# A change to a kernel

A Trainium2 kernel in Tile. Each change is traced through the code before it is run; then its result is given, and at the end why.

## The inputs

From the reference program:

~~~python
D_MODEL = 1024
BATCH = 1
SEQ = 512
DEPTH = 1
GRID_W = 64
CTX_LEN = 256
SSD_HEAD_DIM = 64
SSD_INNER = D_MODEL
SSD_HEADS = SSD_INNER // SSD_HEAD_DIM
SSD_GROUPS = 4
SSD_STATE = 128
SSD_CHUNK = 128
D_CONV = 5
SSD_NORM_EPS = 1e-5
XBC_W = SSD_INNER + 2 * SSD_GROUPS * SSD_STATE
POOL_W = D_MODEL // 2
POOL_WINDOWS = (2, 4, 8, 16)
POOL_GROUPS = len(POOL_WINDOWS)
POOL_GW = POOL_W // POOL_GROUPS
GMLP_W = D_MODEL // 2
GMLP_GROUPS = 4
GMLP_GW = GMLP_W // GMLP_GROUPS
GMLP_CHUNK = 128
LN_EPS = 1e-5
N_BRANCH = 3
MOE_GROUPS = 4
EXPERTS_PER_GROUP = 4
N_EXPERTS = MOE_GROUPS * EXPERTS_PER_GROUP
MOE_TOP_K = 2
D_EXPERT = D_MODEL // 2
RMS_EPS = 1e-6
OFF_Z = 0
OFF_XBC = OFF_Z + SSD_INNER
OFF_DT = OFF_XBC + XBC_W
OFF_POOL = OFF_DT + 2 * SSD_HEADS
OFF_GMLP = OFF_POOL + POOL_W
OFF_GATE = OFF_GMLP + 2 * GMLP_W
PROJ_W = OFF_GATE + N_BRANCH * D_MODEL
kernel_name = 'hybrid_ssd_pool_gmlp_hmoe_dit'
F32 = jnp.float32
~~~

The reference program's inputs, by name, type and shape:

~~~text
x: float32 [1, 512, 1024]
c: float32 [1, 1024]
ctx: float32 [1, 256, 1024]
c_ctx: float32 [1024]
w_mod: float32 [1, 1024, 6144]
b_mod: float32 [1, 6144]
g_norm1: float32 [1, 1024]
g_norm2: float32 [1, 1024]
w_in: float32 [1, 1024, 7712]
conv_w: float32 [1, 5, 2048]
conv_b: float32 [1, 2048]
dt_bias: float32 [1, 2, 16]
a_log: float32 [1, 2, 16]
d_skip: float32 [1, 16]
ssd_norm_g: float32 [1, 1024]
pool_w: float32 [1, 4, 128, 128]
pool_scale: float32 [1, 512]
gmlp_ln_g: float32 [1, 512]
gmlp_ln_b: float32 [1, 512]
gmlp_ws: float32 [1, 4, 128, 128]
gmlp_bs: float32 [1, 4, 128]
w_br_ssd: float32 [1, 1024, 1024]
w_br_pool: float32 [1, 512, 1024]
w_br_gmlp: float32 [1, 512, 1024]
w_o: float32 [1, 1024, 1024]
w_rg: float32 [1, 1024, 4]
b_rg: float32 [1, 4]
w_re: float32 [1, 1024, 16]
b_re: float32 [1, 16]
w_e_in: float32 [1, 16, 1024, 1024]
w_e_out: float32 [1, 16, 512, 1024]
g_final: float32 [1024]
~~~

## The kernel

This version passes the check below. Parts that the changes do not touch are left out, as marked.

~~~python
from contextlib import ExitStack, nullcontext
import concourse.bass as bass
import concourse.tile as tile
from concourse import mybir
from concourse._compat import with_exitstack
FT = mybir.dt.float32
FR = mybir.dt.float32r
BF = mybir.dt.bfloat16
I32 = mybir.dt.int32
AF = mybir.ActivationFunctionType
OP = mybir.AluOpType
PSUM = bass.MemoryType.PSUM
DRAM = bass.MemoryType.DRAM
D = 1024
L = 512
LC = 256
KD = 8
NH = 16
NG = 4
NS = 128
HD = 64
NX = 16
DE = 512
OFF_XBC = 1024
OFF_DT = 3072
OFF_POOL = 3104
OFF_GMLP = 3616
OFF_GATE = 4640
PW = 7712
GW = 64
WINDOWS = (2, 4, 8, 16)
CW = 2 + LC + 2 + L + 2
NOV = 7
def dap(t, off, ap):
    return bass.AP(tensor=t.tensor, offset=t.offset + off, ap=ap)
@with_exitstack
def backbone_kernel(ctx: ExitStack, tc: tile.TileContext, x, c, ctxt, c_ctx, w_mod, b_mod, g_norm1,
# ... lines 38 to 41 left out
    V, S, G, T = nc.vector, nc.scalar, nc.gpsimd, nc.tensor
    def probe(name, t):
        if dbg is not None and name in dbg:
            nc.sync.dma_start(dbg[name], t)
    def pool(name, bufs=1, space=None, side="left"):
        kw = {"space": space} if space else {"reuse_waits": "tile"}
        return tc.tile_pool(name=name, bufs=bufs, **({"side": side} if space is None else {}), **kw)
    cst = ctx.enter_context(pool("cst"))
    drp = ctx.enter_context(pool("drp", space=DRAM))
    eod = drp.tile([2 * L, D], FT)
    rawp = ctx.enter_context(pool("rawp", 4))
    hip = ctx.enter_context(pool("hip", 3))
# ... lines 54 to 56 left out
    tmp = ctx.enter_context(pool("tmp", 3, PSUM))
    small = ctx.enter_context(pool("small", 2))
    def pacc(shape=None):
        return acc.tile(shape or [128, 512], FT, tag="acc", name="pacc")
    def ptmp(shape=None, dt=FT):
        return tmp.tile(shape or [128, 512], dt, tag="tmp", name="ptmp")
    more_hl = []
    nsplit = [0]
    lo_eng = [V]
    def split(raw, n, after=None):
        nsplit[0] += 1
        hp_, lp_ = more_hl if more_hl and nsplit[0] % 4 == 0 else (hip, lop)
        hi = hp_.tile([128, 1024], FR, tag="hi", name="hi")
        lo = lp_.tile([128, 1024], FR, tag="lo", name="lo")
        S.activation(hi[:, :n], raw[:, :n], AF.Copy)
        with tc.issue_after(after.ins) if after else nullcontext():
            lo_eng[0].tensor_tensor(lo[:, :n], raw[:, :n], hi[:, :n].bitcast(FT), op=OP.subtract)
        return hi, lo
    def unit(ap, k, n):
        raw = rawp.tile([128, 1024], FT, tag="raw", name="raw")
        nc.sync.dma_start(raw[:, :k * n].rearrange("p (k n) -> p k n", k=k), ap)
        hi, lo = split(raw, k * n)
        return (hi[:, :k * n].rearrange("p (k n) -> p k n", k=k),
                lo[:, :k * n].rearrange("p (k n) -> p k n", k=k))
    def cols(w, width, k0, k, c0, n):
        return dap(w, k0 * 128 * width + c0, [[width, 128], [128 * width, k], [1, n]])
    def mm3(ps, sh, sl, mh, ml, first, last):
        T.matmul(ps, lhsT=sh, rhs=mh, start=first, stop=False)
        T.matmul(ps, lhsT=sh, rhs=ml, start=False, stop=False)
        T.matmul(ps, lhsT=sl, rhs=mh, start=False, stop=last)
    def rsqrt(outt, ss, n, eps, sl):
        a, y, t = (small.tile([128, 8], FT, tag=f"rs{i}", name=f"rs{i}")[:, sl] for i in range(3))
        V.tensor_scalar(a, ss, 1.0 / n, eps, op0=OP.mult, op1=OP.add)
        S.activation(y, a, AF.Sqrt)
        V.reciprocal(y, y)
        V.tensor_tensor(t, y, y, op=OP.mult)
        V.tensor_tensor(t, t, a, op=OP.mult)
        V.tensor_scalar(t, t, -0.5, 1.5, op0=OP.mult, op1=OP.add)
        V.tensor_tensor(outt, y, t, op=OP.mult)
    def late_rows(stack, rd):
        ap_ = stack.enter_context(pool("lrow"))
        oner = ap_.tile([128, 4], FR)
        V.tensor_copy(oner, ones[:, 0:4])
        def block(b):
            a = ap_.tile([128, D], FT, tag="lacc", name="lacc")
            G.memset(a, 0.0)
            nc.sync.dma_start(a[0:1], dap(b_mod, (2 + b) * D, [[D, 1], [1, D]]))
            for k in range(KD):
                raw = rawp.tile([128, 1024], FT, tag="raw", name="raw")
                nc.sync.dma_start(raw, dap(w_mod, k * 128 * 6144 + (2 + b) * D, [[6144, 128], [1, D]]))
                V.scalar_tensor_tensor(a, raw, sc[:, k:k + 1], a, op0=OP.mult, op1=OP.add)
            hi, lo = split(a, D)
            r = ap_.tile([1, D], FT, name="lr", tag="lr")
            if b == 2:
                gn = ap_.tile([1, D], FT, name="gn2")
                nc.sync.dma_start(gn, dap(g_norm2, 0, [[D, 1], [1, D]]))
            for h in range(2):
                cs = slice(h * 512, (h + 1) * 512)
                pr = ptmp([4, 512])
                T.matmul(pr, lhsT=oner, rhs=hi[:, cs], start=True, stop=False)
                T.matmul(pr, lhsT=oner, rhs=lo[:, cs], start=False, stop=True)
                if b == 2:
                    V.scalar_tensor_tensor(r[:, cs], pr[0:1], 1.0, gn[:, cs], op0=OP.add, op1=OP.mult)
                else:
                    S.activation(r[:, cs], pr[0:1], AF.Copy)
            nc.sync.dma_start(rd[b:b + 1], r)
        return block
    def late_phase(dump):
        mgh, mgl, rowd = dump["mgh"], dump["mgl"], dump["rowd"]
        yp_, hcp = dump["yp_"], dump["hcp"]
        fin = ctx.enter_context(pool("fin"))
        x1 = fin.tile([128, 4, D], FT)
        g2b = fin.tile([128, D], FT)
        more_hl.extend(ctx.enter_context(pool(n)) for n in ("hip2", "lop2"))
        rt = ctx.enter_context(pool("rt"))
        h2d = drp.tile([L, D], FT)
        p6 = ExitStack()
        xp = p6.enter_context(pool("xp2", 2))
        oh = rt.tile([128, 4, 2, 16], FT)
        mb = rt.tile([128, 4, 16], BF)
        rk = rt.tile([128, 4, 16], FT)
        aux = rt.tile([128, 4, 16, 2], FR)
        wsp = rt.tile([128, 4, 16, 2], FR)
        ust = rt.tile([128, 128], BF)
        V.tensor_scalar(ust, jp, 0.0, None, op0=OP.is_gt)
        onb = rt.tile([128, 128], BF)
        V.memset(onb, 1.0)
        thr = rt.tile([128, 4, 4], FT)
# ... lines 145 to 147 left out
        iot = rt.tile([128, 128], FT)
        G.iota(iot, pattern=[[1, 128]], base=-10000, channel_multiplier=0, allow_small_or_imprecise_dtypes=True)
        tb = rt.tile([128, 4, 2], FT)
# ... lines 151 to 154 left out
        off2 = rt.tile([128, 2], FT)
        G.memset(off2[:, 0:1], 1024.0)
        G.memset(off2[:, 1:2], 2048.0)
        V.tensor_copy(aux[:, :, :, 0], tb[:, :, 0:1].to_broadcast([128, 4, 16]))
        g1b = xp.tile([128, D], FT, name="g1b", bufs=1)
        sh2b = xp.tile([128, D], FT, name="sh2b", bufs=1)
        gs2b = xp.tile([128, D], FT, name="gs2b", bufs=1)
        for i, r in enumerate((g1b, sh2b, gs2b, g2b)):
            nc.sync.dma_start(r, dap(rowd, i * D, [[0, 128], [1, D]]))
        mcol = rt.tile([128, 2, KD], FT)
        for i in range(2):
            G.dma_start(mcol[:, i], dap(rowd, (1 + i) * D, [[1, 128], [128, KD]]))
        wrs = rt.tile([128, KD, 20], FT)
# ... lines 168 to 172 left out
        brs = rt.tile([128, 20], FT)
        V.tensor_tensor(brs, pb, brt, op=OP.add)
        s2 = rt.tile([128, 4, 2], FT)
        s3 = rt.tile([128, 4], FT)
        r2 = rt.tile([128, 4], FT)
        lgh = rt.tile([128, 4, 20], FT)
        lg = rt.tile([128, 4, 20], FT)
        h2 = [xp.tile([128, D], FT, name=f"h2{t}", bufs=1) for t in range(4)]
        junk = xp.tile([128, 512], BF, name="junk", bufs=1)
        def evac(t, h, po):
            cs = slice(h * 512, (h + 1) * 512)
            m = h2[t][:, cs]
            V.tensor_tensor(m, po, g1b[:, cs], op=OP.mult)
            V.tensor_tensor(x1[:, t, cs], x1[:, t, cs], m, op=OP.add)
            G.tensor_tensor(m, x1[:, t, cs], gs2b[:, cs], op=OP.mult)
            pt = ptmp([128, 4, 128])
            ht = xp.tile([128, 4, 128], FT, tag="ht", name="ht")
            for k in range(4):
                T.transpose(pt[:, k], x1[:, t, (h * 4 + k) * 128:(h * 4 + k + 1) * 128], ident)
            S.activation(ht, pt, AF.Copy)
            S.activation(junk, x1[:, t, cs], AF.Square, accum_out=s2[:, t, h:h + 1])
            pl = ptmp([128, 20])
            for k in range(4):
                T.matmul(pl, lhsT=ht[:, k], rhs=wrs[:, h * 4 + k], start=k == 0, stop=k == 3)
            if h == 0:
                S.activation(lgh[:, t], pl, AF.Copy)
                return
            V.tensor_tensor(lgh[:, t], lgh[:, t], pl, op=OP.add)
            V.tensor_tensor(s3[:, t:t + 1], s2[:, t, 0:1], s2[:, t, 1:2], op=OP.add)
            r = r2[:, t:t + 1]
            rsqrt(r, s3[:, t:t + 1], D, 1e-6, slice(t, t + 1))
            V.scalar_tensor_tensor(lg[:, t], lgh[:, t], r, brs, op0=OP.mult, op1=OP.add)
            m = h2[t][:, 0:512]
            S.activation(m, m, AF.Copy, scale=r)
            G.tensor_tensor(m, m, sh2b[:, 0:512], op=OP.add)
            m = h2[t][:, 512:D]
            V.scalar_tensor_tensor(m, m, r, sh2b[:, 512:D], op0=OP.mult, op1=OP.add)
            nc.sync.dma_start(h2d[t * 128:(t + 1) * 128], h2[t])
        def wo_unit(u, h):
            return unit(cols(w_o, D, u * 2, 2, h * 512, 512), 2, 512)
        def wo_mm(po, t, u, w):
            ts = slice(t * 128, (t + 1) * 128)
            for kk in range(2):
                k = u * 2 + kk
                mm3(po, mgh[:, k, ts], mgl[:, k, ts], w[0][:, kk], w[1][:, kk], k == 0, k == KD - 1)
        po = [pacc() for _ in range(4)]
        for u in range(4):
            w = wo_unit(u, 0)
# ... lines 221 to 236 left out
    def route(lg, oh, mb, rk, aux, wsp, ust, onb, thr, tb):
        AX = mybir.AxisListType.X
        def sm(shape, name):
            return small.tile([128] + shape, FT, tag=name, name=name, bufs=1)
        def b4(v):
            return v.unsqueeze(3).to_broadcast([128, 4, 4, 4])
# ... lines 243 to 247 left out
        V.tensor_reduce(r, c, axis=AX, op=OP.add)
        r5 = r.rearrange("p (t s) j -> p t s j", t=4)
# ... lines 250 to 263 left out
        def weights():
# ... lines 265 to 280 left out
            V.tensor_copy(wsp[:, :, :, 0], vv[:, :, 0])
            V.tensor_tensor(wsp[:, :, :, 1], vv[:, :, 0], wsp[:, :, :, 0].bitcast(FT), op=OP.subtract)
            probe("wt", wt)
        return weights
    def moe(q):
        rt, fin = q["rt"], q["fin"]
        rk, aux, wsp, iot, h2d, off2 = (q[n] for n in ("rk", "aux", "wsp", "iot", "h2d", "off2"))
        x1, g2b = q["x1"], q["g2b"]
        mb, oh, onb = q["mb"], q["oh"], q["onb"]
        raw2 = ctx.enter_context(pool("raw2", 14, side="right"))
        raw3 = ctx.enter_context(pool("raw3", side="right"))
        mp = ctx.enter_context(pool("mp"))
        xg4 = q["yp_"].tile([128, 4, D], FT, tag="y", name="xg4")
        xg = [xg4[:, i] for i in range(2)]
        G.memset(xg4[:, 0:2], 0.0)
        xhl = q["hcp"].tile([128, 4, KD, 128], FR, tag="h", name="xhl")
# ... lines 297 to 299 left out
        ring = [xg4[:, 2], xg4[:, 3]] + [raw3.tile([128, D], FT, name=f"r{i}") for i in range(7)]
        w1rows = w_e_in.rearrange("a e k n -> (a e k) n")
        w2rows = w_e_out.rearrange("a e k n -> (a e k) n")
        nraw = [0]
        chain = [None]
        def munit(e, k, out_w, widx):
            rows = w2rows if out_w else w1rows
            if widx is None:
                n = nraw[0] % 27
                nraw[0] += 1
                if n < 18:
                    p_, tag = (raw2, "raw2") if n < 14 else (rawp, "raw")
                    raw = p_.tile([128, 1024], FT, tag=tag, name=tag)
                else:
                    raw = ring[n - 18]
                r0 = e * (DE if out_w else D) + k * 128
                nc.sync.dma_start(raw, rows[r0:r0 + 128])
            else:
                raw = rawp.tile([128, 1024], FT, tag="raw", name="raw")
                c0 = k + (KD if out_w else 0)
                G.indirect_dma_start(out=raw, out_offset=None, in_=rows,
                                     in_offset=bass.IndirectOffsetOnAxis(ap=widx[:, c0:c0 + 1], axis=0))
            return split(raw, 1024, chain[0] if widx is None and nraw[0] <= 4 else None)
        def x_t(xgt):
            for h in range(2):
                pt = ptmp([128, 4, 128])
                for k in range(4):
                    T.transpose(pt[:, k], xgt[:, (h * 4 + k) * 128:(h * 4 + k + 1) * 128], ident)
                S.activation(xh[:, h * 4:h * 4 + 4], pt, AF.Copy)
                V.tensor_tensor(xl[:, h * 4:h * 4 + 4], pt, xh[:, h * 4:h * 4 + 4].bitcast(FT), op=OP.subtract)
        def e_in(e, widx=None):
            pg = [pacc(), pacc()]
            for k in range(KD):
                wh, wl = munit(e, k, False, widx)
                for h in range(2):
                    cs = slice(h * 512, (h + 1) * 512)
                    mm3(pg[h], xh[:, k], xl[:, k], wh[:, cs], wl[:, cs], k == 0, k == KD - 1)
            hid = mp.tile([128, 512], FT, tag="hid", name="hid")
            S.activation(hid, pg[0], AF.Silu)
            V.tensor_tensor(hid, hid, pg[1], op=OP.mult)
            return hid
        def hid_t(hid):
            pt = ptmp([128, 4, 128])
            for k in range(4):
                T.transpose(pt[:, k], hid[:, k * 128:(k + 1) * 128], ident)
            S.activation(hh, pt, AF.Copy)
            return hh, hl, V.tensor_tensor(hl, pt, hh.bitcast(FT), op=OP.subtract)
        def e_out(e, hhl, widx=None, w=None, halves=None):
            po = [pacc(), pacc()]
            if halves and w is None:
# ... lines 350 to 360 left out
            return po
        def scatter(eo, idx):
            return G.indirect_dma_start(out=eod[:, :], out_offset=bass.IndirectOffsetOnAxis(ap=idx, axis=0),
                                        in_=eo, in_offset=None, bounds_check=2 * L - 1, oob_is_err=False)
        def store(po, wcol, idx):
            eo = mp.tile([128, D], FT, tag="eo", name="eo")
            for h in range(2):
                cs = slice(h * 512, (h + 1) * 512)
                S.activation(eo[:, cs], po[h], AF.Copy, scale=wcol)
                G.tensor_tensor(eo[:, cs], eo[:, cs], g2b[:, cs], op=OP.mult)
            return scatter(eo, idx)
        idx = rt.tile([128, 2, NX], I32, name="idx")
        toki, rowi = idx[:, 0], idx[:, 1]
        wsl = rt.tile([128, NX], FT, name="wsl")
        def slots(e0, e1, w=None):
            px = ptmp([128, 2, 2, 2])
            for e in range(e0, e1):
                if e not in sels:
                    sels[e] = sel2[e % 2]
                    sel_i[e] = V.tensor_tensor(sels[e], iot[:, None, :].to_broadcast([128, 4, 128]),
                                    rk[:, :, e:e + 1].to_broadcast([128, 4, 128]), op=OP.is_equal)
                for n, what in enumerate((aux, wsp)):
                    if w is None or w == n:
                        for t in range(4):
                            T.matmul(px[:, n, e - e0], lhsT=sels[e][:, t], rhs=what[:, t, e], start=t == 0,
                                     stop=t == 3)
            es = slice(e0, e1)
            if w != 1:
                chain[0] = V.tensor_tensor(idx[:, :, es].rearrange("p a e -> p e a"), px[:, 0, :e1 - e0],
                                off2[:, None, :].to_broadcast([128, e1 - e0, 2]), op=OP.add)
            if w != 0:
                V.tensor_reduce(wsl[:, es], px[:, 1, :e1 - e0], axis=mybir.AxisListType.X, op=OP.add)
        sels, sel_i = {}, {}
        def gather(dst, idx):
            G.indirect_dma_start(out=dst, out_offset=None, in_=h2d[:, :],
                                 in_offset=bass.IndirectOffsetOnAxis(ap=idx, axis=0),
                                 bounds_check=L - 1, oob_is_err=False)
        for e in range(2):
            slots(e, e + 1, 0)
            gather(xg[e], toki[:, e:e + 1])
        with tc.issue_after(sel_i[1].ins):
            q["weights"]()
        for t in ring[2:]:
            V.tensor_copy(t[:, 0:1], xg[1][:, 0:1])
        x_t(xg[0])
        own = {}
        def own_rows(e):
            q_ = mp.tile([128, L], FT, tag="eg", name="tokens")
            tokf = rt.tile([128, 1], FT, name=f"tokf{e}")
            G.iota(q_, pattern=[[1, L]], base=0, channel_multiplier=0, allow_small_or_imprecise_dtypes=True)
            V.tensor_copy(tokf, toki[:, e:e + 1])
            sel = raw2.tile([128, L], FR, tag="raw2", name="own")
            V.tensor_scalar(sel, q_, tokf, None, op0=OP.is_equal)
            eh = raw2.tile([128, D], FR, tag="raw2", name="eh")
            el = raw2.tile([128, D], FR, tag="raw2", name="el")
            def half(h, po):
                cs = slice(h * 512, (h + 1) * 512)
                eg = mp.tile([128, 512], FT, tag="eg", name="eg")
                V.scalar_tensor_tensor(eg, po, wsl[:, e:e + 1], g2b[:, cs], op0=OP.mult, op1=OP.mult)
                S.activation(eh[:, cs], eg, AF.Copy)
                V.tensor_tensor(el[:, cs], eg, eh[:, cs].bitcast(FT), op=OP.subtract)
            def add(pt, t, cs, first):
                ts = slice(t * 128, (t + 1) * 128)
                T.matmul(pt, lhsT=sel[:, ts], rhs=eh[:, cs], start=first, stop=False)
                T.matmul(pt, lhsT=sel[:, ts], rhs=el[:, cs], start=False, stop=not first)
# ... lines 426 to 429 left out
        cnt, nov, inc, bas = (rt.tile([128, NX], FT, name=f"ov{i}") for i in range(4))
        V.tensor_copy(cnt, pc_)
        V.tensor_scalar(nov, cnt, 128.0, None, op0=OP.is_gt)
# ... lines 433 to 438 left out
        V.tensor_tensor(bas, inc, nov, op=OP.subtract)
        tot = rt.tile([1, 1], I32, name="tot")
        V.tensor_copy(tot, inc[0:1, 15:16])
        scat = []
        last = NX - 1
        hid = [None] * NX
        def out_step(e):
            sc_ = store(e_out(e, hid[e]), wsl[:, e:e + 1], rowi[:, e:e + 1])
            for o in scat:
                tc.declare_no_dep(sc_.ins, o.ins, reason="rows of other slots")
            scat.append(sc_)
        for e in range(last + 1):
            hid[e] = e_in(e)
            if e == 0:
                slots(0, 2, 1)
                slots(2, 4)
            if 1 < e + 2 < NX:
                gather(xg[e % 2], toki[:, e + 2:e + 3])
            if 2 * e + 4 < NX:
                slots(2 * e + 4, 2 * e + 6)
            if e < last:
                x_t(xg[(e + 1) % 2])
            if 0 < e < last:
                out_step(e - 1)
            hid[e] = hid_t(hid[e])
            if e == last - 1:
                own[e] = own_rows(e)
                e_out(e, hid[e], halves=own[e][1])
        sf = rt.tile([128, 4, 2], FT, name="sf")
        sv = rt.tile([128, 4], FT, name="sv")
        rf = rt.tile([128, 4], FT, name="rf")
        pre = rt.tile([128, 1], FT, name="pre")
        def add_rows(engs, after={}):
            for t in range(4):
                ev = [raw2.tile([128, D], FT, tag="raw2", name="ev") for _ in range(2)]
                for j in range(2):
                    nc.sync.dma_start(ev[j], dap(eod, (t * 256 + j) * D, [[2 * D, 128], [1, D]]))
                for j in range(2):
                    with tc.issue_after(after[engs[t]].ins) if engs[t] in after else nullcontext():
                        engs[t].tensor_tensor(x1[:, t], x1[:, t], ev[j], op=OP.add)
        def finish(t0, t1):
            rsqrt(rf[:, t0:t1], sv[:, t0:t1], D, 1e-6, slice(t0, t1))
            for t in range(t0, t1):
                o = raw2.tile([128, D], FT, tag="raw2", name="o")
                V.scalar_tensor_tensor(o, x1[:, t], rf[:, t:t + 1], gfb, op0=OP.mult, op1=OP.mult)
                nc.sync.dma_start(out[0, t * 128:(t + 1) * 128], o)
# ... lines 485 to 487 left out
        gfb = raw2.tile([128, D], FT, tag="raw2", name="gfb")
        nc.sync.dma_start(gfb, dap(g_final, 0, [[0, 128], [1, D]]))
        e_out(last, hid[last], w=w, halves=own[last][1])
        tc.keep_in_program_order(S.activation(pre, onb[:, 0:1], AF.Sqrt))
        for t in range(4):
            for h in range(2):
# ... lines 494 to 498 left out
                q_ = mp.tile([128, 512], FT, tag="hid", name="sq")
# ... lines 500 to 503 left out
        with tc.If(more > 0):
            zt = raw2.tile([128, D], FT, tag="raw2", name="zt")
# ... lines 506 to 508 left out
            it = rt.tile([128, 1], FT, name="it")
            V.memset(it, 0.0)
            i16 = rt.tile([128, NX], FT, name="i16")
            G.iota(i16, pattern=[[1, NX]], base=0, channel_multiplier=0, allow_small_or_imprecise_dtypes=True)
            wof = rt.tile([128, 12], FT, name="wof")
# ... lines 514 to 517 left out
            with tc.For_i(0, more, 1):
                ox = rt.tile([128, NX], FT, name="ox")
                oy = rt.tile([128, NX], FT, name="oy")
                o1 = rt.tile([128, 4], FT, name="o1")
# ... lines 522 to 527 left out
                rc = rt.tile([128, 4], FT, name="rc")
                au = rt.tile([128, 4, 4], FR, name="au")
                jj = rt.tile([128, 4, 16], FT, name="jj")
# ... lines 531 to 536 left out
                js = rt.tile([128, 4], FT, name="js")
# ... lines 538 to 546 left out
                ow = rt.tile([128, 1], FT, name="ow")
                ti = rt.tile([128, 2], I32, name="oti")
                V.tensor_tensor(ti, px[:, 0:2], off2, op=OP.add)
                V.tensor_reduce(ow, px[:, 2:4], axis=mybir.AxisListType.X, op=OP.add)
                wf = rt.tile([128, 12], FT, name="wf")
                wi = rt.tile([128, 12], I32, name="wi")
# ... lines 553 to 560 left out
            for t in range(4):
                q_ = raw2.tile([128, D], FT, tag="raw2", name="sq")
                S.activation(q_, x1[:, t], AF.Square, accum_out=sv[:, t:t + 1])
            finish(0, 4)
    jp = cst.tile([128, 128], I32)
    G.iota(jp, pattern=[[1, 128]], base=0, channel_multiplier=-1)
    ident = cst.tile([128, 128], FT)
    V.tensor_scalar(ident, jp, 0.0, None, op0=OP.is_equal)
    mge = cst.tile([128, 128], FT)
    V.tensor_scalar(mge, jp, 0.0, None, op0=OP.is_ge)
    mle = cst.tile([128, 128], FT)
    V.tensor_scalar(mle, jp, 0.0, None, op0=OP.is_le)
    ones = cst.tile([128, 128], FT)
    V.memset(ones, 1.0)
    prow = rawp.tile([128, 1024], FT, tag="raw", name="prow")[:, :128]
# ... lines 576 to 584 left out
    crow = rawp.tile([128, 1024], FT, tag="raw", name="crow")[:80, :128]
# ... lines 586 to 589 left out
    pcol = cst.tile([128, 208], FT)
    V.tensor_copy(pcol[:, :76], pp0[:, :76])
    V.tensor_copy(pcol[:, 128:208], pp0[:, 128:208])
    sc = cst.tile([128, 16], FT)
    S.activation(sc, pcol[:, 0:16], AF.Silu)
    bsc1 = cst.tile([128, 8], FT)
    V.tensor_scalar(bsc1, pcol[:, 32:40], 1.0, None, op0=OP.add)
    dtb = cst.tile([128, 32], FT)
    G.dma_start(dtb, dap(dt_bias, 0, [[0, 128], [1, 32]]))
    aneg = cst.tile([128, 32], FT)
    G.dma_start(aneg, dap(a_log, 0, [[0, 128], [1, 32]]))
    dsk = cst.tile([128, 16], FT)
    G.dma_start(dsk, dap(d_skip, 0, [[0, 128], [1, 16]]))
    brt = cst.tile([128, 20], FT)
    G.dma_start(brt[:, 0:4], dap(b_rg, 0, [[0, 128], [1, 4]]))
    G.dma_start(brt[:, 4:20], dap(b_re, 0, [[0, 128], [1, 16]]))
    wrt = cst.tile([128, KD, 20], FT)
# ... lines 607 to 609 left out
    hcp = ctx.enter_context(pool("hcp"))
    hC = hcp.tile([128, 2, KD, LC], FR, tag="h", name="hC")
    hCh, hCl = hC[:, 0], hC[:, 1]
    htp = ph.enter_context(pool("htp"))
    hTh = htp.tile([128, KD, L], FR)
    hTl = htp.tile([128, KD, L], FR)
    gs = cst.tile([128, KD, 2], FT)
    sh = cst.tile([128, KD, 2], FT)
    cs4 = cst.tile([128, KD, 4], FR)
# ... lines 619 to 621 left out
    sel4 = cst.tile([4, 2], FT)
    V.tensor_tensor(sel4, ident[0:4, 0:2], ident[0:4, 2:4], op=OP.add)
    with ExitStack() as p1:
        xp = p1.enter_context(pool("xp"))
        f1p = p1.enter_context(pool("f1p", 2))
        xt = {}
        ss = cst.tile([128, 6], FT)
        rstd = cst.tile([128, 6], FT)
        def load_x(t):
            xi = xp.tile([128, D], FT, name=f"x{t}")
            src, off = (ctxt, t) if t < 2 else (x, t - 2)
            nc.sync.dma_start(xi, dap(src, off * 128 * D, [[D, 128], [1, D]]))
            xt[t] = xi
            sq = f1p.tile([128, D], FT, tag="sq", name="sq", bufs=1)
            S.activation(sq, xi, AF.Square, accum_out=ss[:, t:t + 1])
        def norm_x(t0, t1):
            rsqrt(rstd[:, t0:t1], ss[:, t0:t1], D, 1e-6, slice(t0, t1))
            for t in range(t0, t1):
                V.tensor_scalar(xt[t], xt[t], rstd[:, t:t + 1], None, op0=OP.mult)
        for hf in range(2):
            pm = [ptmp([4, 512]) for _ in range(2)]
            for k in range(KD):
                raw = rawp.tile([128, 1024], FT, tag="raw", name="raw")
# ... lines 645 to 659 left out
            mrow = f1p.tile([4, 2, 512], FT, tag="mrow", name="mrow")
# ... lines 661 to 667 left out
            def bc(c0):
                return pcol[:, c0 + hf * 4:c0 + hf * 4 + 4].unsqueeze(2).to_broadcast([128, 4, 2])
# ... lines 670 to 672 left out
            for j in range(hf * 4, hf * 4 + 4):
                for dst_h, dst_l, ts, q in ((hTh, hTl, range(2, 6), 0), (hCh, hCl, range(2), 1)):
# ... lines 675 to 678 left out
                    f = f1p.tile([128, 512], FT, tag="f", name="f")
# ... lines 680 to 682 left out
                    V.tensor_tensor(dst_l[:, j, :], f[:, :n], dst_h[:, j, :].bitcast(FT), op=OP.subtract)
    yp_ = ctx.enter_context(pool("yp", side="right"))
    ytok = yp_.tile([128, 4, D], FT, tag="y", name="ytok")
    sq_ = ExitStack()
    ssd = sq_.enter_context(pool("ssd", side="right"))
    dtt = ssd.tile([128, 6, 32], FT)
    ag = ssd.tile([128, 6, 32], FT)
    cdec = ssd.tile([128, 6, 32], FT)
    dtde = ssd.tile([128, 6, 32], FT)
    nag = ssd.tile([128, 6, 32], FT)
    expa = ssd.tile([128, 6, 32], FT)
    agd = drp.tile([4, 4, 2, 4, 128], FT)
    zero = ssd.tile([128, 128], FT)
# ... lines 696 to 698 left out
    def dt_phase():
        with ExitStack() as p:
# ... lines 701 to 707 left out
            dr = dp.tile([32, 768], FT, name="dr")
# ... lines 709 to 713 left out
            w = [dp.tile([128, 6, 32], FT, name=f"dw{i}") for i in range(6)]
# ... lines 715 to 729 left out
            ea = dp.tile([128, 32], FT, name="ea")
# ... lines 731 to 748 left out
            ar = dp.tile([32, 4, 128], FT, name="ar")
# ... lines 750 to 755 left out
    xr = [cvp.tile([128, CW], FT, name=f"xr{i}") for i in range(2)]
# ... lines 757 to 759 left out
    cvw = sq_.enter_context(pool("cvw", 2, side="right"))
    xrn = [0]
    def conv_tile(ct, px, pcx):
# ... lines 763 to 770 left out
        o = cvw.tile([128, CW - 4], FT, tag="cv", name="cv")
        oo = o[:, lo0:]
        def wcol(j):
            return pcol[:, 128 + j * 16 + ct:129 + j * 16 + ct]
# ... lines 775 to 777 left out
        if isC:
            CT[ct - 12] = xtp.tile([128, L], FT, tag="CT", name="CT")
            S.activation(CT[ct - 12], oo, AF.Silu)
            return
        if ct >= 8:
            BT[ct - 8] = xtp.tile([128, L], FT, tag="BT", name="BT")
            btok[ct - 8] = xtp.tile([128, 6, 128], FT, tag="btok", name="btok")
# ... lines 785 to 788 left out
        else:
            S.activation(o, o, AF.Silu)
            xs = o[:, LC + 2:]
            if ct % 2 == 0:
                xtok[ct // 2] = xtp.tile([128, 6, 256], FT, tag="xtok", name="xtok")
# ... lines 794 to 802 left out
    def xbc_tile(ct):
        px = pacc()
        pcx = None
        wh, wl = unit(cols(w_in, PW, 0, KD, OFF_XBC + ct * 128, 128), KD, 128)
        for k in range(KD):
            mm3(px, wh[:, k], wl[:, k], hTh[:, k, :], hTl[:, k, :], k == 0, k == KD - 1)
        if ct < 12:
            if pc2[1] % 2 == 0:
                pc2[0] = cxp.tile([128, 2, LC], FT, tag="cx", name="pc2")
            pcx = pc2[0][:, pc2[1] % 2]
            pc2[1] += 1
            for k in range(KD):
                mm3(pcx, wh[:, k], wl[:, k], hCh[:, k, :], hCl[:, k, :], k == 0, k == KD - 1)
        conv_tile(ct, px, pcx)
# ... lines 817 to 819 left out
    wsT = mixp.tile([128, 4, 128], FT)
    mixb = mixp.tile([128, 4, 128], FT)
    pwt = mixp.tile([128, 4, 128], FT)
    inv = mixp.tile([128, 4, 72], FT)
    def mix_prep():
        mx = rawp.tile([128, 1024], FT, tag="raw", name="mx")
# ... lines 826 to 834 left out
        T.matmul(pr, lhsT=ones, rhs=wsT, start=True, stop=True)
# ... lines 836 to 852 left out
    ep = sq_.enter_context(pool("ep", 2, side="right"))
    epw = sq_.enter_context(pool("epw", 4, side="right"))
    def ssd_group(g):
        xt_ = xtok[g]
        x4 = xt_.rearrange("p t (k d) -> p t k d", k=4)
        def hb(t, a, b, d, n=64):
            return t[:, a:b, d * 16 + g * 4:d * 16 + g * 4 + 4].unsqueeze(3).to_broadcast([128, b - a, 4, n])
        xe = [hp.tile([128, 5, 4, 64], FT, tag=f"xe{d}", name=f"xe{d}") for d in range(2)]
# ... lines 861 to 863 left out
        xd = hp.tile([128, 4, 4, 64], FT, tag="xd", name="xd")
        for k in range(4):
            S.activation(xd[:, :, k], x4[:, 2:6, k], AF.Copy, scale=dsk[:, g * 4 + k:g * 4 + k + 1])
        hin = [hp.tile([128, 4, 4, 64], FT, tag=f"h{d}", name=f"h{d}") for d in range(2)]
        hc = [hp.tile([128, 4, 64], FT, tag=f"hc{d}", name=f"hc{d}") for d in range(2)]
# ... lines 869 to 884 left out
        for cc in range(4):
# ... lines 886 to 889 left out
            w = wts[g, cc]
            cs = CT[g][:, cc * 128:(cc + 1) * 128]
            for d in range(2):
                T.matmul(pfb[:, d], lhsT=cs, rhs=hin[d][:, cc], start=True, stop=True)
            for k in range(4):
                T.matmul(pd[:, k], lhsT=w[:, k, :], rhs=x4[:, 2 + cc, k], start=True, stop=True)
            yv = ytok[:, cc, g * 256:(g + 1) * 256].rearrange("p (k d) -> p k d", k=4)
            t1 = ep.tile([128, 2, 4, 64], FT, tag="y1", name="y1")
            ea = expa[:, 2 + cc].rearrange("p (d h) -> p d h", d=2)[:, :, g * 4:g * 4 + 4]
            V.tensor_tensor(t1, pfb, ea.unsqueeze(3).to_broadcast([128, 2, 4, 64]), op=OP.mult)
            V.tensor_tensor(t1[:, 0], t1[:, 0], t1[:, 1], op=OP.add)
# ... lines 901 to 904 left out
    def ssd_decay(g):
        for cc in range(4):
            t = 2 + cc
            agb = ep.tile([128, 2, 4, 128], FT, tag="agb", name="agb")
# ... lines 909 to 913 left out
            cbl = ep.tile([128, 128], FT, tag="cbl", name="cbl")
            cbu = ep.tile([128, 128], FT, tag="cbu", name="cbu")
            V.tensor_tensor(cbl, pcb, mge, op=OP.mult)
            V.tensor_tensor(cbu, pcb, mle, op=OP.mult)
            w = epw.tile([128, 4, 128], FT, tag="w", name="w")
# ... lines 919 to 931 left out
    def tm_block(w, width, c0):
        pv = [pacc() for _ in range(4)]
        for u in range(4):
            wh, wl = unit(cols(w, width, u * 2, 2, c0, 512), 2, 512)
            for kk in range(2):
                k = u * 2 + kk
                for t in range(4):
                    a, b = hTh[:, k, t * 128:(t + 1) * 128], hTl[:, k, t * 128:(t + 1) * 128]
                    T.matmul(pv[t], lhsT=a, rhs=wh[:, kk], start=k == 0, stop=False)
                    T.matmul(pv[t], lhsT=a, rhs=wl[:, kk], start=False, stop=False)
                    T.matmul(pv[t], lhsT=b, rhs=wh[:, kk], start=False, stop=k == KD - 1)
        return pv
    def cm_block(w, width, c0, sh_, sl_, kn=KD):
        px = [pacc(), pacc()]
        for u in range(kn // 4):
            wh, wl = unit(cols(w, width, u * 4, 4, c0, 256), 4, 256)
            for i in range(2):
                for kk in range(4):
                    k = u * 4 + kk
                    mm3(px[i], wh[:, kk, i * 128:(i + 1) * 128], wl[:, kk, i * 128:(i + 1) * 128],
                        sh_[:, k, :], sl_[:, k, :], k == 0, k == kn - 1)
        return px
    def split_to(dh, dl, f):
        S.activation(dh, f, AF.Copy)
        V.tensor_tensor(dl, f, dh.bitcast(FT), op=OP.subtract)
    def z_block(b):
        pz = tm_block(w_in, PW, b * 512)
        for t in range(4):
            S.activation(ytok[:, t, b * 512:(b + 1) * 512], pz[t], AF.Silu)
    def bc(g):
        xbc_tile(8 + g)
        xbc_tile(12 + g)
    def xx(g):
        xbc_tile(2 * g)
        xbc_tile(2 * g + 1)
# ... lines 967 to 982 left out
    ygh = brp.tile([128, 4, L], FR)
    ygl = brp.tile([128, 4, L], FR)
    yph = brp.tile([128, 4, L], FR)
    ypl = brp.tile([128, 4, L], FR)
    with ExitStack() as p3:
        gp = p3.enter_context(pool("gp"))
        hx = hcp.tile([128, 4096], FT, tag="h", name="hx")
# ... lines 990 to 992 left out
        def v_block():
            pv = tm_block(w_in, PW, OFF_GMLP + 512)
            for t in range(4):
                v = vt[:, t]
                S.activation(v, pv[t], AF.Gelu_apprx_tanh)
                bn = small.tile([128, 6], FT, tag="bn", name="bn")
                mv = small.tile([128, 2], FT, tag="mv", name="mv")
                rv = small.tile([128, 1], FT, tag="rv", name="rv")
                V.bn_stats(bn, v)
                V.bn_aggr(mv, bn)
                rsqrt(rv, mv[:, 1:2], 1.0, 1e-5, slice(0, 1))
                V.tensor_scalar(v, v, mv[:, 0:1], rv, op0=OP.subtract, op1=OP.mult)
        def u_block(b):
            pu = cm_block(w_in, PW, OFF_GMLP + b * 256, hTh, hTl)
            for i in range(2):
                g = b * 2 + i
                u = gp.tile([128, 512], FT, tag="u", name="u", bufs=2)
# ... lines 1010 to 1020 left out
        def pool_block(b, engs):
            pp = cm_block(w_in, PW, OFF_POOL + b * 256, hTh, hTl)
            for i in (1, 0):
                gi = b * 2 + i
                E = engs[i]
# ... lines 1026 to 1033 left out
                bufs = [gp.tile([128, 8, 80], FT, tag=f"b{j}", name=f"b{j}") for j in range(2)]
# ... lines 1035 to 1040 left out
                rp = gp.tile([128, 24, 64], FT, tag="rp", name="rp")
# ... lines 1042 to 1047 left out
                rb = [gp.tile([128, 24, 64], FT, tag="r0", name="r0"), rp]
# ... lines 1049 to 1054 left out
                o = gp.tile([128, 512], FT, tag=f"o", name=f"o", bufs=2)
# ... lines 1056 to 1060 left out
        def pool_out(b):
            for gi in (b * 2, b * 2 + 1):
                py = ptmp()
                T.matmul(py, lhsT=pwt[:, gi], rhs=po_[gi], start=True, stop=True)
                S.activation(yph[:, gi], py, AF.Copy, scale=pcol[:, 64 + gi:65 + gi])
                V.scalar_tensor_tensor(ypl[:, gi], py, pcol[:, 64 + gi:65 + gi], yph[:, gi].bitcast(FT),
                                       op0=OP.mult, op1=OP.subtract)
# ... lines 1068 to 1075 left out
    ysh = brp.tile([128, KD, L], FR)
    ysl = brp.tile([128, KD, L], FR)
    with ExitStack() as p4:
        zp = p4.enter_context(pool("zp"))
        sy = cst.tile([128, 4], FT)
        ry = cst.tile([128, 4], FT)
        for t in range(4):
            q = zp.tile([128, D], FT, tag="sqy", name="sqy")
            S.activation(q, ytok[:, t], AF.Square, accum_out=sy[:, t:t + 1])
        rsqrt(ry, sy, D, 1e-5, slice(0, 4))
        for t in range(4):
            V.tensor_scalar(ytok[:, t], ytok[:, t], ry[:, t:t + 1], None, op0=OP.mult)
        for k in range(KD):
            py = ptmp()
            for t in range(4):
                T.transpose(py[:, t * 128:(t + 1) * 128], ytok[:, t, k * 128:(k + 1) * 128], ident)
            gc = pcol[:, 56 + k:57 + k]
            S.activation(ysh[:, k], py, AF.Copy, scale=gc)
            V.scalar_tensor_tensor(ysl[:, k], py, gc, ysh[:, k].bitcast(FT), op0=OP.mult, op1=OP.subtract)
    mgl = hcp.tile([128, KD, L], FR, tag="h", name="mgl")
    mgh = yp_.tile([128, KD, L], FR, tag="y", name="mgh")
    rowd = drp.tile([4, D], FT)
    with ExitStack() as p5:
        lrow = late_rows(p5, rowd)
        sgp = p5.enter_context(pool("sgp", 2))
        for b in range(4):
            m = [sgp.tile([128, 512], FT, tag=f"mg{i}", name=f"mg{i}", bufs=1) for i in range(2)]
            for j, (gi, wb, kn, bh, bl) in enumerate(((1, w_br_pool, 4, yph, ypl), (2, w_br_gmlp, 4, ygh, ygl),
# ... lines 1104 to 1106 left out
                for i in range(2):
                    q = sgp.tile([128, 512], FT, tag=f"sg{i}", name=f"sg{i}")
# ... lines 1109 to 1111 left out
                for i in range(2):
                    if j == 0:
                        V.tensor_tensor(m[i], sg[i], pb[i], op=OP.mult)
                    else:
                        V.tensor_tensor(sg[i], sg[i], pb[i], op=OP.mult)
                        V.tensor_tensor(m[i], m[i], sg[i], op=OP.add)
                    if j == 2:
                        split_to(mgh[:, b * 2 + i], mgl[:, b * 2 + i], m[i])
# ... lines 1120 to 1124 left out
_INS = ['x', 'c', 'ctx', 'c_ctx', 'w_mod', 'b_mod', 'g_norm1', 'g_norm2', 'w_in', 'conv_w', 'conv_b',
# ... lines 1126 to 1128 left out
def kernel(**inputs):
# ... lines 1130 to 1134 left out
    for name in _INS:
        a = _np.ascontiguousarray(inputs[name])
        arrays[f"in_{name}_dram"] = a
        args.append(nc.dram_tensor(f"in_{name}_dram", a.shape, mybir.dt.from_np(a.dtype),
                                   kind="ExternalInput").ap())
    args.append(nc.dram_tensor("out_0_dram", (1, L, D), FT, kind="ExternalOutput").ap())
# ... lines 1141 to 1145 left out
~~~

## The check

Each version is built for the chip and then run in the instruction-level simulator with its race detector on. The run must end, and the outputs must be finite and agree with the reference within bounds. A version can fail by a data race, a semaphore race, a deadlock, NaN or inf, wrong values, a read of memory that it has not written, or a refusal by the build. The simulator fills memory that was never written with NaN and refuses most reads of bytes that still belong to an earlier tile. Tile gives a tile its slot at its first write; tiles of one tag take their slots in the order in which the code first writes them, while other ready work may be reordered; a deadlock over slots is found when the kernel is built.

## Change 1, to the kernel above

~~~diff
--- before.py
+++ after.py
@@ -130,13 +130,14 @@
         more_hl.extend(ctx.enter_context(pool(n)) for n in ("hip2", "lop2"))
         rt = ctx.enter_context(pool("rt"))
         h2d = drp.tile([L, D], FT)
+        raw3 = ctx.enter_context(pool("raw3"))
         p6 = ExitStack()
         xp = p6.enter_context(pool("xp2", 2))
         oh = rt.tile([128, 4, 2, 16], FT)
         mb = rt.tile([128, 4, 16], BF)
         rk = rt.tile([128, 4, 16], FT)
-        aux = rt.tile([128, 4, 16, 2], FR)
-        wsp = rt.tile([128, 4, 16, 2], FR)
+        aw = rt.tile([128, 4, 16, 4], FR)
+        aux, wsp = aw[:, :, :, 0:2], aw[:, :, :, 2:4]
         ust = rt.tile([128, 128], BF)
         V.tensor_scalar(ust, jp, 0.0, None, op0=OP.is_gt)
         onb = rt.tile([128, 128], BF)
@@ -156,9 +157,9 @@
         G.memset(off2[:, 0:1], 1024.0)
         G.memset(off2[:, 1:2], 2048.0)
         V.tensor_copy(aux[:, :, :, 0], tb[:, :, 0:1].to_broadcast([128, 4, 16]))
-        g1b = xp.tile([128, D], FT, name="g1b", bufs=1)
-        sh2b = xp.tile([128, D], FT, name="sh2b", bufs=1)
-        gs2b = xp.tile([128, D], FT, name="gs2b", bufs=1)
+        g1b = raw3.tile([128, D], FT, tag="r4", name="g1b")
+        sh2b = raw3.tile([128, D], FT, tag="r5", name="sh2b")
+        gs2b = raw3.tile([128, D], FT, tag="r6", name="gs2b")
         for i, r in enumerate((g1b, sh2b, gs2b, g2b)):
             nc.sync.dma_start(r, dap(rowd, i * D, [[0, 128], [1, D]]))
         mcol = rt.tile([128, 2, KD], FT)
@@ -177,7 +178,7 @@
         r2 = rt.tile([128, 4], FT)
         lgh = rt.tile([128, 4, 20], FT)
         lg = rt.tile([128, 4, 20], FT)
-        h2 = [xp.tile([128, D], FT, name=f"h2{t}", bufs=1) for t in range(4)]
+        h2 = [raw3.tile([128, D], FT, tag=f"r{t}", name=f"h2{t}") for t in range(4)]
         junk = xp.tile([128, 512], BF, name="junk", bufs=1)
         def evac(t, h, po):
             cs = slice(h * 512, (h + 1) * 512)
@@ -214,7 +215,7 @@
             ts = slice(t * 128, (t + 1) * 128)
             for kk in range(2):
                 k = u * 2 + kk
-                mm3(po, mgh[:, k, ts], mgl[:, k, ts], w[0][:, kk], w[1][:, kk], k == 0, k == KD - 1)
+                mm3(po, mgh[t // 2][:, k, t % 2 * 128:t % 2 * 128 + 128], mgl[:, k, ts], w[0][:, kk], w[1][:, kk], k == 0, k == KD - 1)
         po = [pacc() for _ in range(4)]
         for u in range(4):
             w = wo_unit(u, 0)
@@ -284,20 +285,24 @@
         return weights
     def moe(q):
         rt, fin = q["rt"], q["fin"]
-        rk, aux, wsp, iot, h2d, off2 = (q[n] for n in ("rk", "aux", "wsp", "iot", "h2d", "off2"))
+        rk, aw, aux, wsp, iot, h2d, off2 = (q[n] for n in ("rk", "aw", "aux", "wsp", "iot", "h2d", "off2"))
         x1, g2b = q["x1"], q["g2b"]
         mb, oh, onb = q["mb"], q["oh"], q["onb"]
         raw2 = ctx.enter_context(pool("raw2", 14, side="right"))
-        raw3 = ctx.enter_context(pool("raw3", side="right"))
+        raw3, (hip2, lop2) = q["raw3"], more_hl
+        more_hl.clear()
         mp = ctx.enter_context(pool("mp"))
-        xg4 = q["yp_"].tile([128, 4, D], FT, tag="y", name="xg4")
-        xg = [xg4[:, i] for i in range(2)]
-        G.memset(xg4[:, 0:2], 0.0)
+        xg2 = q["yp_"].tile([128, 2, D], FT, tag="y1", name="xg2")
+        xg = [xg2[:, i] for i in range(2)]
+        G.memset(xg2, 0.0)
         xhl = q["hcp"].tile([128, 4, KD, 128], FR, tag="h", name="xhl")
         xh, xl = xhl[:, 0], xhl[:, 1]
         hh, hl = xhl[:, 2, 0:4], xhl[:, 2, 4:8]
         sel2 = [xhl[:, 3, 0:4], xhl[:, 3, 4:8]]
-        ring = [xg4[:, 2], xg4[:, 3]] + [raw3.tile([128, D], FT, name=f"r{i}") for i in range(7)]
+        rr = [raw3.tile([128, D], FT, tag=f"r{i}", name=f"r{i}") for i in range(7)]
+        ry_ = q["yp_"].tile([128, 2, D], FT, tag="y0", name="ry")
+        ring = [rr[0], rr[1], ry_[:, 0], ry_[:, 1], hip2.tile([128, D], FT, tag="hi", name="rh"),
+                lop2.tile([128, D], FT, tag="lo", name="rl"), rr[4], rr[2], rr[5], rr[6], rr[3]]
         w1rows = w_e_in.rearrange("a e k n -> (a e k) n")
         w2rows = w_e_out.rearrange("a e k n -> (a e k) n")
         nraw = [0]
@@ -305,7 +310,7 @@
         def munit(e, k, out_w, widx):
             rows = w2rows if out_w else w1rows
             if widx is None:
-                n = nraw[0] % 27
+                n = nraw[0] % 29
                 nraw[0] += 1
                 if n < 18:
                     p_, tag = (raw2, "raw2") if n < 14 else (rawp, "raw")
@@ -327,13 +332,15 @@
                     T.transpose(pt[:, k], xgt[:, (h * 4 + k) * 128:(h * 4 + k + 1) * 128], ident)
                 S.activation(xh[:, h * 4:h * 4 + 4], pt, AF.Copy)
                 V.tensor_tensor(xl[:, h * 4:h * 4 + 4], pt, xh[:, h * 4:h * 4 + 4].bitcast(FT), op=OP.subtract)
-        def e_in(e, widx=None):
+        def e_in(e, widx=None, amid=None):
             pg = [pacc(), pacc()]
             for k in range(KD):
                 wh, wl = munit(e, k, False, widx)
                 for h in range(2):
                     cs = slice(h * 512, (h + 1) * 512)
                     mm3(pg[h], xh[:, k], xl[:, k], wh[:, cs], wl[:, cs], k == 0, k == KD - 1)
+                if amid and k == 3:
+                    amid(e)
             hid = mp.tile([128, 512], FT, tag="hid", name="hid")
             S.activation(hid, pg[0], AF.Silu)
             V.tensor_tensor(hid, hid, pg[1], op=OP.mult)
@@ -373,23 +380,21 @@
         toki, rowi = idx[:, 0], idx[:, 1]
         wsl = rt.tile([128, NX], FT, name="wsl")
         def slots(e0, e1, w=None):
-            px = ptmp([128, 2, 2, 2])
+            px = ptmp([128, 2, 4])
+            cs = slice(0, 4) if w is None else slice(w * 2, w * 2 + 2)
             for e in range(e0, e1):
                 if e not in sels:
                     sels[e] = sel2[e % 2]
                     sel_i[e] = V.tensor_tensor(sels[e], iot[:, None, :].to_broadcast([128, 4, 128]),
                                     rk[:, :, e:e + 1].to_broadcast([128, 4, 128]), op=OP.is_equal)
-                for n, what in enumerate((aux, wsp)):
-                    if w is None or w == n:
-                        for t in range(4):
-                            T.matmul(px[:, n, e - e0], lhsT=sels[e][:, t], rhs=what[:, t, e], start=t == 0,
-                                     stop=t == 3)
+                for t in range(4):
+                    T.matmul(px[:, e - e0, cs], lhsT=sels[e][:, t], rhs=aw[:, t, e, cs], start=t == 0, stop=t == 3)
             es = slice(e0, e1)
             if w != 1:
-                chain[0] = V.tensor_tensor(idx[:, :, es].rearrange("p a e -> p e a"), px[:, 0, :e1 - e0],
+                chain[0] = V.tensor_tensor(idx[:, :, es].rearrange("p a e -> p e a"), px[:, :e1 - e0, 0:2],
                                 off2[:, None, :].to_broadcast([128, e1 - e0, 2]), op=OP.add)
             if w != 0:
-                V.tensor_reduce(wsl[:, es], px[:, 1, :e1 - e0], axis=mybir.AxisListType.X, op=OP.add)
+                V.tensor_reduce(wsl[:, es], px[:, :e1 - e0, 2:4], axis=mybir.AxisListType.X, op=OP.add)
         sels, sel_i = {}, {}
         def gather(dst, idx):
             G.indirect_dma_start(out=dst, out_offset=None, in_=h2d[:, :],
@@ -400,7 +405,7 @@
             gather(xg[e], toki[:, e:e + 1])
         with tc.issue_after(sel_i[1].ins):
             q["weights"]()
-        for t in ring[2:]:
+        for t in ring[8:]:
             V.tensor_copy(t[:, 0:1], xg[1][:, 0:1])
         x_t(xg[0])
         own = {}
@@ -447,15 +452,19 @@
             for o in scat:
                 tc.declare_no_dep(sc_.ins, o.ins, reason="rows of other slots")
             scat.append(sc_)
+        def between(e):
+            if e == 0:
+                slots(2, 4, 0)
+            elif e == 1:
+                slots(0, 2, 1)
+                slots(2, 4, 1)
+                slots(4, 6)
+            elif 2 * e + 2 < NX:
+                slots(2 * e + 2, 2 * e + 4)
+            if e + 2 < NX:
+                gather(xg[e % 2], toki[:, e + 2:e + 3])
         for e in range(last + 1):
-            hid[e] = e_in(e)
-            if e == 0:
-                slots(0, 2, 1)
-                slots(2, 4)
-            if 1 < e + 2 < NX:
-                gather(xg[e % 2], toki[:, e + 2:e + 3])
-            if 2 * e + 4 < NX:
-                slots(2 * e + 4, 2 * e + 6)
+            hid[e] = e_in(e, amid=between)
             if e < last:
                 x_t(xg[(e + 1) % 2])
             if 0 < e < last:
@@ -682,7 +691,7 @@
                     S.activation(dst_h[:, j, :], f[:, :n], AF.Copy)
                     V.tensor_tensor(dst_l[:, j, :], f[:, :n], dst_h[:, j, :].bitcast(FT), op=OP.subtract)
     yp_ = ctx.enter_context(pool("yp", side="right"))
-    ytok = yp_.tile([128, 4, D], FT, tag="y", name="ytok")
+    ytok = [yp_.tile([128, 2, D], FT, tag=f"y{i}", name="ytok")[:, j] for i in range(2) for j in range(2)]
     sq_ = ExitStack()
     ssd = sq_.enter_context(pool("ssd", side="right"))
     dtt = ssd.tile([128, 6, 32], FT)
@@ -893,7 +902,7 @@
                 T.matmul(pfb[:, d], lhsT=cs, rhs=hin[d][:, cc], start=True, stop=True)
             for k in range(4):
                 T.matmul(pd[:, k], lhsT=w[:, k, :], rhs=x4[:, 2 + cc, k], start=True, stop=True)
-            yv = ytok[:, cc, g * 256:(g + 1) * 256].rearrange("p (k d) -> p k d", k=4)
+            yv = ytok[cc][:, g * 256:(g + 1) * 256].rearrange("p (k d) -> p k d", k=4)
             t1 = ep.tile([128, 2, 4, 64], FT, tag="y1", name="y1")
             ea = expa[:, 2 + cc].rearrange("p (d h) -> p d h", d=2)[:, :, g * 4:g * 4 + 4]
             V.tensor_tensor(t1, pfb, ea.unsqueeze(3).to_broadcast([128, 2, 4, 64]), op=OP.mult)
@@ -957,7 +966,7 @@
     def z_block(b):
         pz = tm_block(w_in, PW, b * 512)
         for t in range(4):
-            S.activation(ytok[:, t, b * 512:(b + 1) * 512], pz[t], AF.Silu)
+            S.activation(ytok[t][:, b * 512:(b + 1) * 512], pz[t], AF.Silu)
     def bc(g):
         xbc_tile(8 + g)
         xbc_tile(12 + g)
@@ -1081,19 +1090,19 @@
         ry = cst.tile([128, 4], FT)
         for t in range(4):
             q = zp.tile([128, D], FT, tag="sqy", name="sqy")
-            S.activation(q, ytok[:, t], AF.Square, accum_out=sy[:, t:t + 1])
+            S.activation(q, ytok[t], AF.Square, accum_out=sy[:, t:t + 1])
         rsqrt(ry, sy, D, 1e-5, slice(0, 4))
         for t in range(4):
-            V.tensor_scalar(ytok[:, t], ytok[:, t], ry[:, t:t + 1], None, op0=OP.mult)
+            V.tensor_scalar(ytok[t], ytok[t], ry[:, t:t + 1], None, op0=OP.mult)
         for k in range(KD):
             py = ptmp()
             for t in range(4):
-                T.transpose(py[:, t * 128:(t + 1) * 128], ytok[:, t, k * 128:(k + 1) * 128], ident)
+                T.transpose(py[:, t * 128:(t + 1) * 128], ytok[t][:, k * 128:(k + 1) * 128], ident)
             gc = pcol[:, 56 + k:57 + k]
             S.activation(ysh[:, k], py, AF.Copy, scale=gc)
             V.scalar_tensor_tensor(ysl[:, k], py, gc, ysh[:, k].bitcast(FT), op0=OP.mult, op1=OP.subtract)
     mgl = hcp.tile([128, KD, L], FR, tag="h", name="mgl")
-    mgh = yp_.tile([128, KD, L], FR, tag="y", name="mgh")
+    mgh = [yp_.tile([128, KD, 256], FR, tag=f"y{i}", name="mgh") for i in range(2)]
     rowd = drp.tile([4, D], FT)
     with ExitStack() as p5:
         lrow = late_rows(p5, rowd)
@@ -1116,7 +1125,9 @@
                         V.tensor_tensor(sg[i], sg[i], pb[i], op=OP.mult)
                         V.tensor_tensor(m[i], m[i], sg[i], op=OP.add)
                     if j == 2:
-                        split_to(mgh[:, b * 2 + i], mgl[:, b * 2 + i], m[i])
+                        for n in range(2):
+                            ns = slice(n * 256, n * 256 + 256)
+                            split_to(mgh[n][:, b * 2 + i], mgl[:, b * 2 + i, ns], m[i][:, ns])
             lrow(b)
     bp.close()
     ph.close()
~~~

### Trace

1. The diff, in order.
 - `raw3` opens in `late_phase` on the left, before `p6`.
 - `aux` and `wsp` become column pairs 0:2 and 2:4 of one tile `aw`.
 - `g1b`, `sh2b`, `gs2b` take raw3 tags r4 to r6, and `h2` takes r0 to r3.
 - `mgh` becomes two tiles (tags y0, y1), split by token half.
 - `moe` takes `raw3` from `q`, unpacks and clears `more_hl`, makes `xg2` (y1) and `ry_` (y0), and builds an 11-entry ring. The modulus goes from 27 to 29.
 - `e_in` gains a callback `amid` after k == 3.
 - `slots` uses `px` of [128, 2, 4] and one matmul per t.
 - The touch copies run over `ring[8:]`.
 - `between` replaces the slot and gather calls after `e_in`.
 - `ytok` becomes a list of four views, with its users adapted.

2. Space. `xp2` loses seven [128, 1024] fp32 tiles, 7 × 4 KiB = 28 KiB, and `raw3` gains the same 28 KiB on the same side. In `moe` those 28 KiB move from right to left. The two y tags are 8 KiB each against one of 16 KiB. Growth is nil, so no sum is needed.

3. `aw` writers. `V.tensor_copy(aux[:, :, :, 0], ...)` and the `wsp` copies in `weights()` now land in `aw`. Does a 4-column read meet unwritten `wsp`? `slots(e, e + 1, 0)` reads columns 0:2 only. The first call with `w` None is `slots(4, 6)`, traced after `q["weights"]()`. The writer of aux column 1 lies in lines not printed and reaches the same view name. Nothing unwritten is read through the printed lines.

4. PSUM in `slots`. `px` is 2 × 4 fp32 = 32 bytes in one bank. Each e runs start at t = 0 to stop at t = 3 before the next e starts. The Trainium skill's PSUM page says that a first matmul clears the written-bits of the whole bank but not the data, so the finished group of e0 keeps its values when e0 + 1 starts. With w = 0 the add reads `px[:, :n, 0:2]`, written by `cs` = 0:2; with w = 1 the reduce reads 2:4, written by `cs` = 2:4. Operand shapes agree: [128, n, 2] for the add, and [128, n, 2] to [128, n] for the reduce.

5. y tags. `ytok` holds two tiles; index t maps to tile t // 2, half t % 2. `mgh[t // 2][:, k, t % 2 * 128 : +128]` for t = 3 gives tile 1, columns 128:256, which is token 384 on. The writer puts `m[i][:, 256:512]` into `mgh[1]`, so this matches. `xg2` follows `mgh[1]` in y1, and `ry_` follows `mgh[0]` in y0. `G.memset(xg2, 0.0)` covers both halves before any gather.

6. Ring. 14 + 4 + 11 = 29 matches the modulus, and n = 28 reads `ring[10]`. `ring[8:]` is rr[5], rr[6], rr[3]; the remaining ring buffers are first written whole by their weight DMA. Their older tenants (h2, `g1b`, `mgh`, the hi and lo tiles) have all accesses traced before. Is there a cycle over slots? Each new tile waits only for work of the earlier phase, and each tag has one successor in order. None appears in the printed lines.

7. `more_hl` holds two pools when unpacked, and after `clear()` `split` falls back to `hip, lop`. The dictionary that carries `aw` and `raw3` is built in lines left out, so nothing is decided from it.

8. `between` gathers. At e = 0, `slots(2, 4, 0)` sets idx for 2 and 3, then xg[0] receives expert 2. At e = 1, xg[1] receives expert 3. At e = 2, `slots(6, 8)` runs, and xg[0] receives expert 4, whose idx came from `slots(4, 6)` at e = 1. At e = 6, `slots(14, 16)`. At e = 13, expert 15. At e = 14 neither runs. Each buffer was consumed by `x_t` before its refill is traced, so Tile holds the gather until the transposes finish.

9. Selection buffers. Which one-hot does `slots(0, 2, 1)` multiply with, now that it is traced later? The line is `sels[e] = sel2[e % 2]`, and `sel2 = [xhl[:, 3, 0:4], xhl[:, 3, 4:8]]` has two buffers. Sequence by hand:
 - before the loop: sel2[0] holds the one-hot of expert 0, sel2[1] that of expert 1;
 - e = 0, mid: `slots(2, 4, 0)` finds 2 and 3 missing from `sels`, and writes `is_equal` of `rk` for 2 into sel2[0] and for 3 into sel2[1];
 - e = 1, mid: `slots(0, 2, 1)` finds 0 and 1 present, so `if e not in sels` skips the recomputation. `sels[0]` is still a view of sel2[0], which now holds expert 2; `sels[1]` holds expert 3.

10. Does anything restore them? Before the change `slots(0, 2, 1)` preceded `slots(2, 4)` in the e = 0 trip, with the buffers still holding 0 and 1. No such order remains. Tile's tracking orders these matmuls after the overwrite, because that is program order, so there is no race and no read of unwritten bytes: the stale name simply reads other finite data.

11. Effect. The matmul sums `aw[:, t, 0, 2:4]`, the weights of expert 0, through the slots of expert 2. Slot s of `wsl[:, 0]` thus gets the expert-0 weight of the token sitting in slot s of expert 2, not that of the token in slot s of expert 0. `wsl[:, 1]` mixes 1 with 3 likewise.
 `out_step(0)`, called in trip e = 1 after `e_in(1)`, then runs `store(..., wsl[:, 0:1], rowi[:, 0:1])`, which scales each row of expert 0 by that wrong weight; expert 1 follows at e = 2. The scattered rows go to `eod`, and `add_rows` adds them to `x1`. Every token routed to expert 0 or 1 is affected.

12. The remaining slots. `slots(2, 4, 1)` at e = 1 comes before `slots(4, 6)` overwrites sel2, so experts 2 and 3 are right. Later experts compute both parts in one call and are right too.

13. Weighing. No build refusal, deadlock, race or unwritten read follows from the printed lines. The aliased `sels[0]` and `sels[1]` occur on every schedule and give finite but wrong weights for two of sixteen experts. The forecast is a run that ends, with outputs outside the bounds of the reference.

Verdict before the run: it gives wrong values (chance of passing: 4 in 100).

### Result

The version deadlocked.

~~~text
DeadlockException: Deadlock detected!
Tile hx_2942 (needed by I-3005, InstMemset from kernel.py::1038) is waiting for a slot of tag 'h' of pool 'hcp' (bufs=1); all of that tag's slots are held by hC_129.
Tile ytok_528 (needed by I-1201, InstActivation from kernel.py::969) is waiting for a slot of tag 'y0' of pool 'yp' (bufs=1); all of that tag's slots are held by ytok_527.
Tile ytok_530 (needed by I-1203, InstActivation from kernel.py::969) is waiting for a slot of tag 'y1' of pool 'yp' (bufs=1); all of that tag's slots are held by ytok_529.
Tile agb_2152 (needed by I-2153, InstDMACopy from kernel.py::918) is waiting for a slot of tag 'agb' (without tag= or offset=, a tile's tag is its name) of pool 'ep' (bufs=2); all of that tag's slots are held by agb_2098, agb_2125.
Tile y1_1784 (needed by I-1785, InstTensorTensor from kernel.py::908) is waiting for a slot of tag 'y1' (without tag= or offset=, a tile's tag is its name) of pool 'ep' (bufs=2); all of that tag's slots are held by y1_1314, y1_1341.
Tile ptmp_1804 (needed by I-1805, InstMatmult from kernel.py::902) is waiting for a slot of tag 'tmp' of pool 'tmp' (bufs=3); all of that tag's slots are held by ptmp_1776, ptmp_1777, ptmp_1790.
Tile w_2133 (needed by I-2134, InstActivation from kernel.py::931) is waiting for a slot of tag 'w' (without tag= or offset=, a tile's tag is its name) of pool 'epw' (bufs=4); all of that tag's slots are held by w_1649, w_1676, w_1703, w_2106.
Tile hi_2302 (needed by I-2304, InstActivation from kernel.py::71) is waiting for a slot of tag 'hi' (without tag= or offset=, a tile's tag is its name) of pool 'hip' (bufs=3); all of that tag's slots are held by hi_2212, hi_2242, hi_2272.
Tile cv_2081 (needed by I-2082, InstActivation from kernel.py::784) is waiting for a slot of tag 'cv' (without tag= or offset=, a tile's tag is its name) of pool 'cvw' (bufs=2); all of that tag's slots are held by cv_1888, cv_2005.
[cut]
~~~

## Trying a fix

The message, cut at its end, says that ytok_528 waits for tag y0 while ytok_527 holds it, and ytok_530 for y1 behind ytok_529. The changed `ytok` comprehension calls `yp_.tile` once per (i, j): four tiles, two per tag, with bufs=1. All four serve both `z_block` calls and stay in use up to the transposes, so neither tag can be freed. The other listed waits are likely downstream. A repair can create one tile per i, then slice both halves; this keeps the 8 KiB tags. The `mgh` comprehension already does so. Independently, step 9 found that `slots(0, 2, 1)` runs after sel2 is overwritten; it must precede `slots(2, 4, 0)`, because xhl has no spare selection buffer.

~~~diff
--- before.py
+++ after.py
@@ -455,7 +455,7 @@
         def between(e):
             if e == 0:
+                slots(0, 2, 1)
                 slots(2, 4, 0)
             elif e == 1:
-                slots(0, 2, 1)
                 slots(2, 4, 1)
                 slots(4, 6)
@@ -692,5 +692,6 @@
                     V.tensor_tensor(dst_l[:, j, :], f[:, :n], dst_h[:, j, :].bitcast(FT), op=OP.subtract)
     yp_ = ctx.enter_context(pool("yp", side="right"))
-    ytok = [yp_.tile([128, 2, D], FT, tag=f"y{i}", name="ytok")[:, j] for i in range(2) for j in range(2)]
+    yt_ = [yp_.tile([128, 2, D], FT, tag=f"y{i}", name="ytok") for i in range(2)]
+    ytok = [yt_[i][:, j] for i in range(2) for j in range(2)]
     sq_ = ExitStack()
     ssd = sq_.enter_context(pool("ssd", side="right"))
~~~

Each y tag now has one ytok tile, followed by one mgh tile and one tile of `moe`, so the two reported waits vanish without extra space. The weight matmuls of experts 0 and 1 read their own one-hots before experts 2 and 3 replace them, and `q["weights"]()` is still traced earlier. The risk is a later slot cycle among the reused ring buffers or in left-out users of the split tiles; the printed order shows none, so a pass is likelier than not. Chance of passing: 82 in 100.

The patched version passed the check.

The run confirms that both edits together pass the check; neither was tested alone, and the patched version was not run on a chip. The `ytok` edit cures the deadlock and keeps the split. The other edit gives up deferring the weights of experts 0 and 1 to e = 1. "it must precede `slots(2, 4, 0)`" is too strong: rebuilding their one-hots, then those of 2 and 3, would also do. "both `z_block` calls" guesses at left-out lines.

## Why change 1 failed

The rule comes from the language and the message: tiles of one tag share its bufs slots, and a slot is freed only after every access of its tile. The first `V.tensor_scalar(ytok[t], ...)` needs `rsqrt(ry, sy, ...)` over four columns, hence Squares of all the tiles, so the holder of each tag waits for the tile queued behind it. Before the change one `[128, 4, D]` tile held all four quarters.

On a chip. The build stops while the instructions are being ordered, so no program exists and nothing reaches a chip.

The trace in hindsight. Step 5 failed: "`ytok` holds two tiles; index t maps to tile t // 2, half t % 2". Step 1's "a list of four views" is true, but it leaves open how many tiles the views belong to. The `[:, j]` was read as selecting halves of a shared tile, and the `tile` calls were not counted.

Step 6's answer on cycles is false for the same reason: "Each new tile waits only for work of the earlier phase, and each tag has one successor in order." In the failing version tag y0 has two `ytok` tiles, then `mgh`, then `ry_`. Step 13's claim that no deadlock follows falls with it, and so does its forecast of a run that ends. Step 2's figures are right in bytes per tag but do not count tiles.

Step 11's "Every token routed to expert 0 or 1" is too wide: `wsl` covers only 128 slots of an expert, and the overflow loop makes its own weight `ow`. The stale `sels[0]` and `sels[1]` of steps 9 to 11 follow from the printed code, but no run showed them: the build stopped first, and the patched version mends both faults at once. In it `slots(0, 2, 1)` again precedes the overwrite, at e = 0.

To carry over. When one tile is split into a list of views, count how often the `tile()` call itself is evaluated in the comprehension, and compare the live tiles per tag with bufs. If a later step needs all of them at once, too few slots close a cycle.
